# A change to a kernel

A Trainium2 kernel in raw Bass. Each change is traced through the code before it is run; then its result is given, and at the end why.

## The inputs

From the reference program:

~~~python
D_MODEL = 1024
BATCH = 1
SEQ = 512
DEPTH = 2
N_EVEN = (DEPTH + 1) // 2
N_ODD = DEPTH // 2
EPS = 1e-6
NEG_INF = -1e30
A_GROUPS = 4
A_GROUP_DIM = 128
A_CHUNK = 128
A_WIDTH = A_GROUPS * A_GROUP_DIM
B_HEADS = 8
B_KV_HEADS = 2
B_HEAD_DIM = 64
B_WIDTH = B_HEADS * B_HEAD_DIM
B_KV_WIDTH = B_KV_HEADS * B_HEAD_DIM
CMP_BLOCK = 32
CMP_STRIDE = 16
CMP_HIDDEN = 128
SLC_BLOCK = 64
SLC_TOPK = 16
WINDOW = 512
Q_BLOCK = 128
N_BRANCH = 3
MIX_WIDTH = A_WIDTH + B_WIDTH
EVEN_IN = 2 * A_WIDTH + B_WIDTH + 6 * B_KV_WIDTH + N_BRANCH * B_HEADS
EVEN_SPLITS = [int(c) for c in np.cumsum([A_WIDTH, A_WIDTH, B_WIDTH] + [B_KV_WIDTH] * 6)]
C_HEADS = 8
C_HEAD_DIM = 128
C_WIDTH = C_HEADS * C_HEAD_DIM
C_CHUNK = 64
ODD_IN = 4 * C_WIDTH
P_HEADS = 8
P_QDIM = 256
P_NKEYS = 128
P_TOPK = 16
P_EXPERTS = P_NKEYS * P_NKEYS
P_TOK_BLOCK = 128
kernel_name = "hybrid_gmlp_nsa_hgrn2_peer"
_drawn_inputs = setup_inputs
def setup_inputs(seed: int = 0) -> dict:
    key = jax.random.key(seed)
    ks = jax.random.split(key, 24)
    nrm = lambda k, shape, sc: jax.random.normal(k, shape, jnp.float32) * sc
    gain = lambda k, shape: 1.0 + 0.02 * jax.random.normal(k, shape, jnp.float32)
    return {
        "x": nrm(ks[0], (BATCH, SEQ, D_MODEL), 1.0),
        "norm_mix": gain(ks[1], (DEPTH, D_MODEL)),
        "norm_ffn": gain(ks[2], (DEPTH, D_MODEL)),
        "final_norm": gain(ks[3], (D_MODEL,)),
        "even_w_in": nrm(ks[4], (N_EVEN, D_MODEL, EVEN_IN), D_MODEL ** -0.5),
        "gmlp_ln_w": gain(ks[5], (N_EVEN, A_WIDTH)),
        "gmlp_w_s": nrm(ks[6], (N_EVEN, A_GROUPS, A_CHUNK, A_CHUNK), A_CHUNK ** -0.5),
        "gmlp_b_s": gain(ks[7], (N_EVEN, A_GROUPS, A_CHUNK)),
        "nsa_cmp_pos": nrm(ks[8], (N_EVEN, CMP_BLOCK, B_HEAD_DIM), 0.1),
        "nsa_ck_w1": nrm(ks[9], (N_EVEN, CMP_BLOCK * B_HEAD_DIM, CMP_HIDDEN), (CMP_BLOCK * B_HEAD_DIM) ** -0.5),
        "nsa_ck_w2": nrm(ks[10], (N_EVEN, CMP_HIDDEN, B_HEAD_DIM), CMP_HIDDEN ** -0.5),
        "nsa_cv_w1": nrm(ks[11], (N_EVEN, CMP_BLOCK * B_HEAD_DIM, CMP_HIDDEN), (CMP_BLOCK * B_HEAD_DIM) ** -0.5),
        "nsa_cv_w2": nrm(ks[12], (N_EVEN, CMP_HIDDEN, B_HEAD_DIM), CMP_HIDDEN ** -0.5),
        "even_w_out": nrm(ks[13], (N_EVEN, MIX_WIDTH, D_MODEL), MIX_WIDTH ** -0.5),
        "odd_w_in": nrm(ks[14], (N_ODD, D_MODEL, ODD_IN), D_MODEL ** -0.5),
        "hgrn_lower_bounds": nrm(ks[15], (DEPTH, C_WIDTH), 0.1),
        "hgrn_norm_w": gain(ks[16], (N_ODD, C_WIDTH)),
        "odd_w_out": nrm(ks[17], (N_ODD, C_WIDTH, D_MODEL), C_WIDTH ** -0.5),
        "peer_w_q": nrm(ks[18], (DEPTH, D_MODEL, P_HEADS * P_QDIM), D_MODEL ** -0.5),
        "peer_keys": nrm(ks[19], (DEPTH, P_HEADS, 2, P_NKEYS, P_QDIM // 2), (P_QDIM // 2) ** -0.5),
        "peer_u": nrm(ks[20], (DEPTH, P_EXPERTS, D_MODEL), D_MODEL ** -0.5),
        "peer_v": nrm(ks[21], (DEPTH, P_EXPERTS, D_MODEL), P_HEADS ** -0.5),
    }
def setup_inputs(seed=0):
    import zlib
    import numpy as np
    out = dict(_drawn_inputs(seed))
    spreads = {}
    factors = {'final_norm': 3.001, 'gmlp_ln_w': 2.728, 'hgrn_lower_bounds': 4.699, 'hgrn_norm_w': 3.397}
    for name, (base, spread) in spreads.items():
        noise = np.random.default_rng([zlib.crc32(name.encode()), seed]).standard_normal(out[name].shape)
        drawn = base * np.exp(spread * noise) if base else spread * noise
        out[name] = __import__('jax').numpy.asarray(drawn.astype(out[name].dtype))
    for name, factor in factors.items():
        out[name] = (out[name] * factor).astype(out[name].dtype)
    return out
~~~

## The kernel

This version passes the check below. Parts that the changes do not touch are left out, as marked.

~~~python
import concourse.bass as bass
from concourse import mybir
from contextlib import ExitStack
D_MODEL = 1024
SEQ = 512
DEPTH = 2
P = 128
TB = SEQ // P
KC = D_MODEL // P
EPS = 1e-6
NEG = -1e30
A_GROUPS = 4
# ... lines 13 to 21 left out
P_HEADS = 8
TOPK = 16
NKEYS = 128
ROW = 2 * D_MODEL
NBUF = 8
HALF = 2 * P
BLOCK = P_HEADS * TOPK
PHASE = 2 * BLOCK
SLOTS = DEPTH * TB * BLOCK
ALL_UNITS = SLOTS // TOPK
SLAB = (KC + 1) * HALF
WIDE = HALF + CMP_STRIDE
UNITS = 16
ATT = 102
HEADS_AT, HEAD_PACE = 20, 19
EVEN_AT = (-1000, 0)
# ... lines 38 to 44 left out
        self.sem = sem
    def at(self, n):
        return n + 1
class Chain:
    def __init__(self, eng, sem):
        self.eng, self.sem, self.n = eng, sem, 0
# ... lines 51 to 59 left out
    def reset(self):
        self.eng.sem_clear(self.sem)
        self.n = 0
def build(nc, x, wcol_mix, w_ffn, w_fin, w_even, ln_w, ws_t, b_s, pos, ck1, ck2, cv1, cv2, w_out_e,
# ... lines 64 to 70 left out
    with ExitStack() as ctx:
# ... lines 72 to 75 left out
        def event(name):
            return Event(sem(name))
# ... lines 78 to 99 left out
        RG = sb("region_g", [P, NBUF * ROW])
        RH = sb("region_h", [P, 4 * D_MODEL])
        RC = sb("region_c", [P, 5632])
        X = sb("x_res", [P, TB + 1, D_MODEL])
        ident_t = sb("ident", [P, P])
        ident = ident_t[:]
# ... lines 106 to 113 left out
        PS = ctx.enter_context(nc.psum_tensor("ps", [P, 8, 512], fp32))
# ... lines 115 to 117 left out
        hTh = ta(KC, HALF)
        headT = ta(C_HEADS, HALF)
        qTs = ta(2, HALF)
        dots = ta(2 * TOPK)
        gact = ta(2 * TOPK)
        wts = ta(2 * TOPK)
# ... lines 124 to 172 left out
        gath = carve(RG, 0, NBUF, ROW)
# ... lines 174 to 183 left out
        ring = tp(2 * P_HEADS, 2 * P)
# ... lines 185 to 202 left out
        pool_chain, dve_chain, act_chain = sem("pool_chain"), sem("dve_chain"), sem("act_chain")
# ... lines 204 to 208 left out
        lb_raw, lb_sig, masks_built = event("lb_raw"), event("lb_sig"), event("masks_built")
        n_ss, n_rs, n_xn, n_xT, n_hT = (event(n) for n in ("n_ss", "n_rs", "n_xn", "n_xT", "n_hT"))
        k_half, f_half, f_done, f_out, g_done, g_out = (event(n) for n in ("k_half", "f_half", "f_done", "f_out", "g_done", "g_out"))
        pos_set, hid_zero, c_half, hid_done, hid_out, cmp_done, cmp_out = (
            event(n) for n in ("pos_set", "hid_zero", "c_half", "hid_done", "hid_out", "cmp_done", "cmp_out"))
        cs_done, cz_ready, ce_ready, pc_ready = (event(n) for n in ("cs_done", "cz_ready", "ce_ready", "pc_ready"))
        v_half, v_done, v_out, u_half, u_done, u_out = (
            event(n) for n in ("v_half", "v_done", "v_out", "u_half", "u_done", "u_out"))
        ln_ss, ln_rs, ln_done, mix_done, a_ready, aT_done, aT_out = (
            event(n) for n in ("ln_ss", "ln_rs", "ln_done", "mix_done", "a_ready", "aT_done", "aT_out"))
        sc_done, z_ready, p_ready, coef_ready, ps_ready, pT_done, pT_out = (
            event(n) for n in ("sc_done", "z_ready", "p_ready", "coef_ready", "ps_ready", "pT_done", "pT_out"))
# ... lines 221 to 226 stand in the diff
            event(n) for n in ("qf_done", "ig_done", "sig_ready", "qg_free", "fg_ready", "lf_ready", "dd_ready",
                               "e_ready"))
        ke_ready, qe_ready, kd_ready, lv_done, lv_out, kdT_done, kdT_out, kv_done, s_ready = (
            event(n) for n in ("ke_ready", "qe_ready", "kd_ready", "lv_done", "lv_out", "kdT_done", "kdT_out",
                               "kv_done", "s_ready"))
        o_done, oss_ready, og_ready, ogT_done, ogT_out, pw_done, res_out = (
            event(n) for n in ("o_done", "oss_ready", "og_ready", "ogT_done", "ogT_out", "pw_done", "res_out"))
        pw_used = event("pw_used")
        routed, gexp_in, gexp_out = event("routed"), event("gexp_in"), event("gexp_out")
        dots_ready, w_ready, scaled_row = event("dots_ready"), event("w_ready"), event("scaled_row")
        slot_done, vd_done = event("slot_done"), event("vd_done")
        acc_out, f_ss, fin_done = event("acc_out"), event("f_ss"), event("fin_done")
        sumT_out, sum_back = event("sumT_out"), event("sum_back")
        gathered = [sem(f"gathered{i}") for i in range(NBUF)]
# ... lines 241 to 248 left out
            return ap.unsqueeze(len(shape)).broadcast_to(shape + [n])
        def bmid(ap, n):
            return ap.unsqueeze(1).broadcast_to([ap.shape[0], n, ap.shape[1]])
# ... lines 252 to 264 stand in the diff
                return 4 + bank if bank < 2 else bank
            return bank if o == 0 and bank < 2 else 2 + bank
        def rows_bank(job, t):
            return 6 if t or job > 1 else 4 * job
        def on_dve(s):
            return s % TOPK in (ATTENDED_ROWS if s in ATTENDED else DVE_ROWS[s // PHASE])
# ... lines 271 to 285 left out
        class Threads:
            def __init__(self, *gens):
                self.gens = [[next(g), g] for g in gens]
            def run(self, tick):
                while True:
                    due = [t for t in self.gens if t[0] is not None and t[0] <= tick]
                    if not due:
                        return
# ... lines 294 to 304 stand in the diff
        def even_slabs(q):
            out_ = [(("F", q, i), ((k_half, q), (f_done, 4 * q + 1), (f_half, q), (f_done, 4 * q + 3))[i])
                    for i in range(4)]
# ... lines 308 to 310 left out
            out_ += [(("U", q, i), ((u_half, q), (u_done, 2 * q + 1))[i]) for i in range(2)]
            return out_ + output_slabs(q)
        def output_slabs(o):
            return [(("O", o, j), (pw_used, 3 * o + j) if j < 3 else (pw_done, 4 * o + 3)) for j in range(4)]
        def routing_slabs(job, pair):
            n = P_HEADS * job + 2 * pair + 1
            return [(("R", job, pair, 0), (r_q, n)), (("R", job, pair, 1), (r_sc, n))]
        def odd_slabs(q):
            return [(("H", q, h, half_), (ig_done, C_HEADS * q + h)) for h in range(C_HEADS) for half_ in range(2)]
        first_order = even_slabs(0)
        F0, F1, F2, F3, G_, C0, C1, V0, V1, U0, U1, O0, O1, O2, O3 = even_slabs(1)
        R0 = [routing_slabs(0, pair) for pair in range(4)]
        order_ = [(*R0[0][0], 0), (*R0[0][1], 1), (*F0, 2), (*F1, 3), (*R0[1][0], 0), (*R0[1][1], 1), (*F2, 2),
# ... lines 324 to 326 left out
        for job in range(1, 4):
# ... lines 328 to 331 left out
            routes = [e for pair in range(4) for e in routing_slabs(job, pair)]
            order_ += [(*e, 4 if i % 4 == 2 else (place + i % 4 - i % 4 // 3) % 3) for i, e in enumerate(routes)]
        order_ = [(name, slot, user) for name, user, slot in order_]
        first_at = {name: i for i, (name, _) in enumerate(first_order)}
        slab_at = {name: i for i, (name, _, _) in enumerate(order_)}
# ... lines 337 to 345 left out
        def slab_of(*name):
            if name in first_at:
                return first_slabs[first_at[name] % 7]
            return slabs[order_[slab_at[name]][1]]
        def slab_there(eng, *name):
            if name in first_at:
                i = first_at[name]
                eng.wait_ge(first_in[i % 7], 16 * (i // 7 + 1))
            else:
                i = slab_at[name]
                eng.wait_ge(slab_in[order_[i][1]], slab_level[i])
        @block.sync
        def _(sp):
# ... lines 359 to 361 left out
            def dram_of(name):
# ... lines 363 to 379 left out
                _, job, pair, half_ = name
                return w_q[job // 2][:, 4 * half_:4 * half_ + 4, pair * 512:(pair + 1) * 512]
            def load(dst, name, there):
# ... lines 383 to 388 left out
                if name[0] == "R":
                    _, job, pair, half_ = name
# ... lines 391 to 443 left out
            sp.wait_ge(r_sc.sem, r_sc.at(4 * P_HEADS - 1))
# ... lines 445 to 450 left out
        def _(pool):
# ... lines 452 to 543 left out
            def mixers():
                yield from even_pieces(0)
                yield from even_pieces(1)
                yield from level_masks()
                for q in range(2):
                    yield from odd_pieces(q)
                yield from final_pieces()
            def routings():
# ... lines 552 to 571 stand in the diff
            a = nc.scalar
            link = Chain(act, act_chain)
            def even_pieces(q):
                t0 = EVEN_AT[q]
                if q == 0:
# ... lines 577 to 584 left out
                    for t in range(2):
                        yield t0 + 6 * t + 3
                        act.wait_ge(n_rs.sem, n_rs.at(t))
                        a.activation(XNr[2 - t], X[:, t, :], ACT.Copy, scale=est[:, t, 2:3]).then_inc(n_xn.sem, 1)
                spare = XNr[2]
                for t in range(2 * q):
# ... lines 591 to 597 left out
                    a.activation(spare, X[:, 2 * q + t, :], ACT.Copy, scale=est[:, t, 2:3]).then_inc(n_xn.sem, 1)
                for i in range(4):
# ... lines 600 to 608 left out
                    else:
                        bank = (6, 2)[i - 2]
# ... lines 611 to 634 left out
                a.activation(vcmp[:], PS[0:N_CMP, 7, 192:192 + 2 * HD], ACT.Copy).then_inc(cmp_out.sem, 1)
# ... lines 636 to 665 left out
            def gated_out(q, t):
                n = 2 * q + t
                act.wait_ge(aT_done.sem, aT_done.at(n))
                a.activation(headT[:, 0:4, t * P:(t + 1) * P], v3(PS[:, 7 - t, :], 4), ACT.Copy).then_inc(aT_out.sem, 1)
# ... lines 670 to 677 left out
            def scaled(q, u):
# ... lines 679 to 681 left out
                for br in range(2):
                    last = a.activation(zs[:, par, br, 0:nk], zs[:, par, br, 0:nk], ACT.Copy, scale=coef[:, par, br:br + 1])
                last.then_inc(ps_ready.sem, 1)
            def probabilities_out(q, u, br):
# ... lines 686 to 689 left out
                last = a.activation(pT[:, br, 0:nt, u % 2 * P:(u % 2 + 1) * P], v3(PS[:, 6, 0:nt * P], nt), ACT.Copy)
                last.then_inc(pT_out.sem, 1)
                if br == 1 and u % 2 == 1:
# ... lines 693 to 699 stand in the diff
            def transposed_rows(job, t):
                act.wait_ge(r_xT.sem, r_xT.at(2 * job + t))
                bank = rows_bank(job, t)
                a.activation(hTh[:, :, t * P:(t + 1) * P], PS[:, bank:bank + 2, :].rearrange("p a (b c) -> p (a b) c", b=4),
                             ACT.Copy).then_inc(r_hT.sem, 1)
            def routing_pieces(job):
                t0 = NORM_TICK[job]
                b0 = 2 * job
                for t in range(2):
                    yield t0 + NORM_GAP[job] * t
                    if job > 1 and t:
                        transposed_rows(job, 0)
# ... lines 712 to 734 stand in the diff
                a.activation(headT[:, h, :], PS[:, 7, HALF:2 * HALF], ACT.Copy, scale=hgcol[:, h:h + 1]
                             ).then_inc(ogT_out.sem, 1)
            def odd_pieces(q):
                s0 = PHASE * (q + 1)
                for t in range(2):
# ... lines 740 to 747 left out
                    a.activation(spare, X[:, 2 * q + t, :], ACT.Copy, scale=mst[:, t, 2:3]).then_inc(m_xn.sem, 1)
                for h in range(C_HEADS):
# ... lines 750 to 777 left out
                    a.activation(kdT, PS[:, 6, 0:HALF], ACT.Copy).then_inc(kdT_out.sem, 1)
# ... lines 779 to 791 left out
            def routings():
                for job in range(4):
                    yield from routing_pieces(job)
            def soft(n):
                act.wait_ge(gexp_in.sem, gexp_in.at(n))
                a.activation(gexp, best, ACT.Exp, bias=gstat[:, 0:1], accum_out=gstat[:, 1:2]).then_inc(gexp_out.sem, 1)
            def weigh(s):
                n, k = s // TOPK, s % TOPK
                c = (n % 2) * TOPK + k
# ... lines 801 to 804 left out
                i = a.activation(wts[:, c:c + 1], gact[:, c:c + 1], ACT.Copy, scale=gate[:, n % 2, k:k + 1])
                if on_dve(s):
                    i.then_inc(w_ready.sem, 1)
# ... lines 808 to 814 stand in the diff
                        if s == BLOCK * TURNED.stop:
                            act.wait_ge(sum_back.sem, sum_back.at(len(TURNED) - 1))
                        a.activation(diag[:, pe_n(s) % NBUF, :], ident, ACT.Copy, scale=wts[:, c:c + 1]
                                     ).then_inc(scaled_row.sem, 1)
            def final_squares(b):
                act.wait_ge(acc_out.sem, acc_out.at(TB + b))
                a.activation(headT.rearrange("p a b -> p (a b)")[:, 0:D_MODEL], X[:, b, :], ACT.Square, scale=1.0 / 32,
# ... lines 822 to 834 stand in the diff
                    final_squares(FINAL_SLOTS.index(s))
                if s % TOPK == TOPK - 1:
                    link.reset()
            threads.run(SLOTS)
            final_squares(TB - 1)
        @block.vector
        def _(dve):
            v = nc.vector
            link = Chain(dve, dve_chain)
            def even_pieces(q):
                t0 = EVEN_AT[q]
# ... lines 846 to 850 left out
                for t in range(2):
# ... lines 852 to 855 left out
                    v.tensor_tensor(hTe[:, :, t * P:(t + 1) * P], src.rearrange("p a (b c) -> p (a b) c", b=4),
                                    bc(wcol[:, 0, :], P), ALU.mult).then_inc(n_hT.sem, 1)
# ... lines 858 to 889 left out
                v.tensor_tensor(pc3, pc3, bc(csum[:], N_CMP), ALU.mult).then_inc(pc_ready.sem, 1)
                for t in range(2):
# ... lines 892 to 900 left out
                    v.tensor_reduce(mt, v3(gsq, 4), AXX, ALU.add).then_inc(ln_ss.sem, 1)
# ... lines 902 to 904 left out
                    v.tensor_tensor(v3(gvt, 4), v3(gvt, 4), bc(lnr[:, t, :], P), ALU.mult).then_inc(ln_done.sem, 1)
                for t in range(2):
# ... lines 907 to 910 left out
                    for gr in range(A_GROUPS):
                        cols = slice(gr * P, (gr + 1) * P)
                        last = v.scalar_tensor_tensor(gu[:, t, cols], PS[:, 7 - t, cols], bs_sb[:, gr:gr + 1], gu[:, t, cols],
                                                      ALU.add, ALU.mult)
                    last.then_inc(a_ready.sem, 1)
                for step in range(2, 4 * UNITS + 2, 2):
                    yield t0 + ATT + step
                    if step % 4 == 0:
# ... lines 919 to 924 stand in the diff
                nk = (2 * q + t + 1) * P
                dve.wait_ge(sc_done.sem, sc_done.at(n))
                after(dve, pT_done, 2 * (n - 2) + 1)
                z = zs[:, par, :, 0:nk]
                link(v.scalar_tensor_tensor(z, bmid(alibi[:, SEQ - nk:SEQ], 2), slope8(head_of(e, 2 * pair + c)),
                                            PS[:, 2:4, 0:nk], ALU.mult, ALU.add))
                link(v.tensor_reduce(nmax[:, par, :], z, AXX, ALU.max))
                v.tensor_scalar(nmax[:, par, :], nmax[:, par, :], -0.125, None, ALU.mult).then_inc(z_ready.sem, 1)
            def coefficients(q, u):
                n, par = UNITS * q + u, u % 2
                pair, t, e, c = unit(u)
                h = head_of(e, 2 * pair + c)
                dve.wait_ge(p_ready.sem, p_ready.at(n))
                link(v.reciprocal(coef[:, par, :], sums[:, par, :]))
                v.tensor_tensor(coef[:, par, :], coef[:, par, :], gates[:, 2 * q + t, 3 * h + 1:3 * h + 3], ALU.mult
                                ).then_inc(coef_ready.sem, 1)
            def added_out(o, bank):
                dve.wait_ge(pw_done.sem, pw_done.at(4 * o + bank))
                xs = X[:, 2 * (o % 2) + bank // 2, bank % 2 * 512:(bank % 2 + 1) * 512]
                v.tensor_tensor(xs, xs, PS[:, out_bank(o, bank), :], ALU.add).then_inc(res_out.sem, 1)
            def normed_rows(job, t):
# ... lines 946 to 948 left out
                v.scalar_tensor_tensor(XNr[b % 3], X[:, b % TB, :], rst[:, t, 1:2], wrow, ALU.mult, ALU.mult
                                       ).then_inc(r_xn.sem, 1)
            def routing_pieces(job):
# ... lines 952 to 957 stand in the diff
                b_ = bb.rearrange(halves, h=2, l=l)
                d_ = D[:, lev, :].rearrange(halves, h=2, l=l)
# ... lines 960 to 962 left out
            def queries_decayed(lev):
                l = 1 << lev
                d_ = D[:, lev, :].rearrange(halves, h=2, l=l)[:, :, 1, :]
                return v.tensor_tensor(d_, qs.rearrange(halves, h=2, l=l)[:, :, 1, :], d_, ALU.mult)
            def levels_out(n, pair):
                dve.wait_ge(lv_done.sem, lv_done.at(4 * n + pair))
                if pair:
                    after(dve, lv_out, 4 * n + pair - 1)
                if n == 0 and pair == 0:
                    dve.wait_ge(masks_built.sem, masks_built.at(0))
                for lev in (2 * pair, 2 * pair + 1):
# ... lines 974 to 976 left out
            def odd_pieces(q):
                s0 = PHASE * (q + 1)
                for t in range(2):
                    yield s0 + 6 * t + 5
                    dve.wait_ge(m_xT.sem, m_xT.at(2 * q + t))
                    v.tensor_tensor(hTh[:, :, t * P:(t + 1) * P], PS[:, 6:8, :].rearrange("p a (b c) -> p (a b) c", b=4),
                                    bc(wcol[:, 1, :], P), ALU.mult).then_inc(m_hT.sem, 1)
# ... lines 984 to 987 left out
                for h in range(C_HEADS):
# ... lines 989 to 995 left out
                    v.scalar_tensor_tensor(gs, gs, 1.0, gi[:, :, P:2 * P], ALU.add, ALU.mult).then_inc(qg_free.sem, 1)
# ... lines 997 to 1018 left out
                    v.tensor_tensor(qd, qs, eb, ALU.mult).then_inc(kd_ready.sem, 1)
# ... lines 1020 to 1029 left out
                    first, second = PS[:, 6, HALF:HALF + P], PS[:, 6, HALF + P:2 * HALF]
# ... lines 1031 to 1034 left out
                    else:
                        v.scalar_tensor_tensor(S0, carry[:, h, :], eb[:, P - 1:P], first, ALU.mult, ALU.add
# ... lines 1037 to 1040 left out
                    for t in range(2):
                        cols = slice(t * P, (t + 1) * P)
                        i = v.scalar_tensor_tensor(ob[:, cols], PS[:, 7, cols], ost[:, t:t + 1],
                                                   gsb[:, h % 2, cols],
                                                   ALU.mult, ALU.mult)
                    i.then_inc(og_ready.sem, 1)
                for bank in range(4):
                    yield head_tick(q, 7) + 26 + bank
                    added_out(2 + q, bank)
# ... lines 1050 to 1056 stand in the diff
                    yield from odd_pieces(q)
            def routings():
# ... lines 1059 to 1065 stand in the diff
                    link.need(m[p])
                    i = v.max_index(itop[:, p, 0:8], vtop[:, p, 0:8], s[:, p, :])
                link(i)
            def others(n):
                s = v3(ring[:, n % 16, :], 2)
# ... lines 1071 to 1087 left out
            def best_2():
                link(v.max(best[:, 8:16], cand2))
                link.mark(v.max_index(bpos[:, 8:16], best[:, 8:16], cand2))
                v.tensor_scalar(gstat[:, 0:1], best[:, 0:1], -1.0, None, ALU.mult).then_inc(gexp_in.sem, 1)
# ... lines 1092 to 1101 left out
            def gates_of(n):
# ... lines 1103 to 1110 left out
                v.tensor_scalar(gate[:, e, :], gexp, gstat[:, 2:3], None, ALU.mult).then_inc(routed.sem, 1)
            def early_ranking(n, step):
                if n >= ALL_UNITS:
                    return
                if step == 0:
                    first_best(n)
                if step == 1:
                    others(n)
                if step == 2:
                    second_best(n)
                if step == 3:
                    indices_as_floats()
            def late_ranking(n, step):
                if n >= ALL_UNITS:
                    return
                if step == 0:
                    sums_of_pairs()
                if step == 1:
                    best_1()
                if step == 2:
                    best_2()
                if step == 3:
                    places()
                if step in (4, 5):
# ... lines 1135 to 1145 stand in the diff
                n, k = s // TOPK, s % TOPK
# ... lines 1147 to 1153 stand in the diff
                v.tensor_copy(v3(sumT, 2), PS[:, 0:2, :]).then_inc(sumT_out.sem, 1)
            def block_out(b):
                if b in TURNED:
                    dve.wait_ge(sum_back.sem, sum_back.at(TURNED.index(b)))
# ... lines 1158 to 1160 left out
                xb = v3(X[:, b % TB, :], 2)
                v.tensor_tensor(xb, xb, PS[:, 0:2, :], ALU.add).then_inc(acc_out.sem, 1)
            def final_norm(b):
                dve.wait_ge(f_rs.sem, f_rs.at(b))
                dve.wait_ge(fin_in, 16)
                v.scalar_tensor_tensor(X[:, b, :], X[:, b, :], final_rstd[:, b:b + 1], wfin, ALU.mult, ALU.mult
# ... lines 1167 to 1179 stand in the diff
            for s in range(SLOTS):
                n, k = s // TOPK, s % TOPK
                dot_product(s)
                if s >= 2 and on_dve(s - 2):
                    row_added(s - 2)
                if s % BLOCK == 1 and s // BLOCK - 1 in TURNED:
# ... lines 1186 to 1192 stand in the diff
                threads.run(s)
                if s - 3 in FINAL_SLOTS:
                    final_norm(FINAL_SLOTS.index(s - 3))
                if k == TOPK - 1:
                    link.need(link.n)
                    link.reset()
            threads.run(SLOTS)
# ... lines 1200 to 1202 left out
        def _(pe):
            t = nc.tensor
            def even_pieces(q):
                t0 = EVEN_AT[q]
                for r in range(2):
                    yield t0 + 6 * r + 3
                    pe.wait_ge(n_xn.sem, n_xn.at(2 * q + r))
                    if q:
                        pe.wait_ge(r_hT.sem, r_hT.at(1))
# ... lines 1212 to 1214 left out
                for half_ in range(2):
                    W = slab_of("F", q, half_)[:, 0:KC * HALF].rearrange("p (c n) -> p c n", n=2 * HALF)
# ... lines 1217 to 1229 left out
                for half_ in range(2):
                    W = slab_of("F", q, 2 + half_)[:, 0:KC * HALF].rearrange("p (c n) -> p c n", n=2 * HALF)
# ... lines 1232 to 1243 left out
                W = slab_of("G", q)[:, 0:KC * 280].rearrange("p (c n) -> p c n", n=280)
# ... lines 1245 to 1254 left out
                for kv in range(2):
                    W = slab_of("C", q, kv)
# ... lines 1257 to 1335 left out
            def value_channels(q, i, part):
                slab_there(pe, "V", q, i)
                W = slab_of("V", q, i)[:, 0:KC * HALF].rearrange("p (c n) -> p c n", n=2 * HALF)
# ... lines 1339 to 1347 left out
            def gate_channels(q, i, part):
                slab_there(pe, "U", q, i)
                W = slab_of("U", q, i)[:, 0:KC * HALF].rearrange("p (c n) -> p c n", n=2 * HALF)
# ... lines 1351 to 1376 left out
            def scores(q, u):
                n = UNITS * q + u
                pair, r, e, c = unit(u)
# ... lines 1380 to 1399 left out
            def compressed_transposes(q, u):
                n = UNITS * q + u
                pair, r, e, _ = unit(u)
# ... lines 1403 to 1409 left out
            def values(q, u):
                n = UNITS * q + u
                pair, r, e, _ = unit(u)
# ... lines 1413 to 1415 left out
                if e == 0:
                    after(pe, pv_out, n // 4 - 1)
# ... lines 1418 to 1422 left out
            def row_transposes(src, done, bank=6):
                for c in range(KC):
                    i = t.transpose(PS[:, bank + c // 4, (c % 4) * P:(c % 4 + 1) * P], src[:, c * P:(c + 1) * P], ident)
# ... lines 1426 to 1432 stand in the diff
                    elif job > 1 and r:
                        pe.wait_ge(r_hT.sem, r_hT.at(2 * job))
                    elif job < 2:
                        pe.wait_ge(pv_out.sem, pv_out.at(4 * job + 3))
# ... lines 1437 to 1474 stand in the diff
                if part in (0, 2):
                    slab_there(pe, "H", q, h, part // 2)
# ... lines 1477 to 1481 left out
                for c in (2 * (part % 4), 2 * (part % 4) + 1):
                    if part < 8:
                        i = t.matmul(PS[:, 2, o * HALF:(o + 1) * HALF], W[:, c % 4, o * P:(o + 1) * P], hTh[:, c, :],
                                     start=c == 0, stop=c == KC - 1)
                    else:
                        i = t.matmul(PS[:, 3, o * HALF:(o + 1) * HALF], hTh[:, c, o * P:(o + 1) * P],
                                     W[:, c % 4, HALF:2 * HALF], start=c == 0, stop=c == KC - 1)
# ... lines 1489 to 1492 left out
            def output_piece(o, j, bank):
                slab_there(pe, "O", o, j)
                W = slab_of("O", o, j)[:, 0:2 * D_MODEL].rearrange("p (c n) -> p c n", n=D_MODEL)
                if o >= 2:
                    q = o - 2
                    pe.wait_ge(ogT_out.sem, ogT_out.at(C_HEADS * q + 2 * j + 1))
                    if bank < 2:
                        pe.wait_ge(qg_free.sem, qg_free.at(C_HEADS * q + 7))
                    else:
                        pe.wait_ge(lv_out.sem, lv_out.at(4 * (C_HEADS * q + 7) + bank))
                else:
# ... lines 1504 to 1510 stand in the diff
                        pe.wait_ge(scored.sem, scored.at(P_HEADS - 1))
                r, half_ = bank // 2, bank % 2
                for c in (2 * j, 2 * j + 1):
                    i = t.matmul(PS[:, out_bank(o, bank), :], headT[:, c, r * P:(r + 1) * P],
                                 W[:, c % 2, half_ * 512:(half_ + 1) * 512], start=c == 0, stop=c == C_HEADS - 1)
                if j == 3:
                    i.then_inc(pw_done.sem, 1)
                elif bank == 3:
                    i.then_inc(pw_used.sem, 1)
            def level_pair(q, n, pair):
                if n == C_HEADS * q and pair < 2:
                    pe.wait_ge(scored.sem, scored.at(P_HEADS * (q + 2) - 1))
                after(pe, lv_out, 4 * n + pair - 2)
                pe.wait_ge(ke_ready.sem, ke_ready.at(4 * n + pair))
                pe.wait_ge(qe_ready.sem, qe_ready.at(2 * n + pair // 2))
# ... lines 1526 to 1532 left out
            def odd_pieces(q):
                s0 = PHASE * (q + 1)
                for r in range(2):
                    yield s0 + 6 * r + 3
                    pe.wait_ge(m_xn.sem, m_xn.at(2 * q + r))
                    pe.wait_ge(r_hT.sem, r_hT.at(2 * (q + 1) + 1))
# ... lines 1539 to 1597 left out
            def mixers():
                for q in range(2):
                    yield from even_pieces(q)
                for q in range(2):
                    yield from odd_pieces(q)
            def routings():
                for job in range(4):
                    yield from routing_pieces(job)
            def row_product(s):
                b = s // BLOCK
                first = all(on_dve(r) for r in range(b * BLOCK, s))
                last = all(on_dve(r) for r in range(s + 1, (b + 1) * BLOCK))
                if first and b:
                    if b - 1 in TURNED:
                        sums_turned(b - 1)
                    after(pe, acc_out, b - 1)
                pe.wait_ge(scaled_row.sem, scaled_row.at(pe_n(s)))
# ... lines 1615 to 1627 stand in the diff
                pe.wait_ge(sumT_out.sem, sumT_out.at(TURNED.index(b)))
                for c in range(KC):
                    i = t.transpose(PS[:, c // 4, c % 4 * P:(c % 4 + 1) * P], sumT[:, c * P:(c + 1) * P], ident)
                i.then_inc(sum_back.sem, 1)
            pe.wait_ge(half_set, 1)
            threads = Threads(mixers(), routings())
            threads.run(-1)
            for s in range(SLOTS):
                threads.run(s)
                if not on_dve(s):
                    row_product(s)
            threads.run(SLOTS)
# ... lines 1640 to 1695 left out
~~~

## The check

Each version is built for the chip and then run in the instruction-level simulator with its race detector on. The run must end, and the outputs must be finite and agree with the reference within bounds. A version can fail by a data race, a semaphore race, a deadlock, NaN or inf, wrong values, a read of memory that it has not written, or a refusal by the build. The simulator fills memory that was never written with NaN and refuses most reads of bytes that still belong to an earlier tile.

## Change 1, to the kernel above

~~~diff
--- before.py
+++ after.py
@@ -221,6 +221,7 @@
         pcT_done, pcT_out, pv_done, pv_out = (event(n) for n in ("pcT_done", "pcT_out", "pv_done", "pv_out"))
         r_ss, r_xn, r_xT, r_hT, r_q, r_qo, r_sc, scored, ranked = (
             event(n) for n in ("r_ss", "r_xn", "r_xT", "r_hT", "r_q", "r_qo", "r_sc", "scored", "ranked"))
+        e_q, e_qo, e_sc, e_scored = (event(n) for n in ("e_q", "e_qo", "e_sc", "e_scored"))
         r_rs, o_rs, f_rs = event("r_rs"), event("o_rs"), event("f_rs")
         m_ss, m_rs, m_xn, m_xT, m_hT = (event(n) for n in ("m_ss", "m_rs", "m_xn", "m_xT", "m_hT"))
         qf_done, ig_done, sig_ready, qg_free, fg_ready, lf_ready, dd_ready, e_ready = (
@@ -252,13 +253,13 @@
         def v3(ap, a):
             return ap.rearrange("p (a b) -> p a b", a=a)
         def unit(u):
-            return u // 8, u // 4 % 2, u // 2 % 2, u % 2
+            return u // 4 % 2, u // 8, u // 2 % 2, u % 2
         def head_of(e, c):
             return 4 * e + c
         def slope8(h):
             return 8.0 * 2.0 ** -(h + 1)
         FIRST_OUT = {8: (0, 0), 10: (0, 1), 12: (0, 2), 14: (0, 3), 16: (1, 0), 18: (1, 1), 20: (1, 2), 24: (1, 3),
-                     28: (2, 0), 32: (2, 1), 44: (2, 2), 48: (2, 3), 58: (3, 0), 60: (3, 1)}
+                     28: (2, 0), 32: (2, 1), 40: (3, 0), 42: (3, 1), 58: (2, 2), 62: (2, 3)}
         SECOND_OUT = {14: (0, 0), 18: (0, 1), 22: (1, 0), 26: (1, 1), 34: (2, 0), 38: (2, 1), 58: (3, 0), 60: (3, 1)}
         def out_bank(o, bank):
             if o == 1:
@@ -294,11 +295,17 @@
                     first = min(due, key=lambda t: t[0])
                     first[0] = next(first[1], None)
         NORM_AT = HEADS_AT + 7 * HEAD_PACE + 30
-        NORM_TICK = (EVEN_AT[0] + ATT + 69, ATT + 70, PHASE + NORM_AT, 2 * PHASE + NORM_AT)
-        NORM_GAP = (6, 12, 4, 4)
+        EARLY = EVEN_AT[0] + ATT
+        NORM_TICK = (EARLY + 47, ATT + 70, PHASE + NORM_AT, 2 * PHASE + NORM_AT)
+        NORM_GAP = (28, 12, 4, 4)
+        FIRST_HEADS = (1, 0, 2, 3, 4, 5, 6, 7)
+        FREE_ROWS = 5
+        UNIT_1 = {2: (0,), 3: (1,), 4: (2, 3), 5: (4,), 6: (5,), 7: (6,), 8: (7,), 9: (8, 9), 10: (10,)}
+        def head_at(job, place_):
+            return place_ if job else FIRST_HEADS[place_]
         def route_tick(job, h):
             if job == 0:
-                return (-90, -60, 2, 14, 32, 44, 62, 74)[h]
+                return (-60, 0, 5, 14, 32, 44, 62, 74)[h]
             return NORM_TICK[job] + (22 if job == 1 else 9) + 7 * h - h % 2
         def head_tick(q, h):
             return PHASE * (q + 1) + HEADS_AT + HEAD_PACE * h
@@ -552,20 +559,24 @@
                 for job in range(4):
                     yield from routing_pieces(job)
             threads = Threads(mixers(), routings())
-            threads.run(-80)
-            pool.wait_ge(pw_done.sem, pw_done.at(3))
-            link.reset()
+            threads.run(EARLY + 60)
+            pool.wait_ge(pw_used.sem, pw_used.at(1))
             for s in range(SLOTS):
                 n, k = s // TOPK, s % TOPK
+                if s == FREE_ROWS:
+                    threads.run(-80)
+                    pool.wait_ge(pw_done.sem, pw_done.at(3))
+                    link.reset()
                 if k == 0:
                     pool.wait_ge(routed.sem, routed.at(n))
                 row_freed(pool, s - NBUF)
                 c = (n % 2) * TOPK + k
                 g.indirect_dma_start(
-                    out=gath[:, s % NBUF, :], out_offset=None, in_=uv[s // (2 * PHASE)],
+                    out=gath[:, (s + 1) % NBUF, :], out_offset=None, in_=uv[s // (2 * PHASE)],
                     in_offset=bass.IndirectOffsetOnAxis(ap=experts[:, c:c + 1], axis=0),
-                ).then_inc(gathered[s % NBUF], 16)
-                threads.run(s - NBUF)
+                ).then_inc(gathered[(s + 1) % NBUF], 16)
+                if s >= FREE_ROWS:
+                    threads.run(s - NBUF)
             threads.run(SLOTS)
         @block.scalar
         def _(act):
@@ -693,7 +704,7 @@
                     act.wait_ge(pcT_done.sem, pcT_done.at(n // 2))
                     a.activation(pcT, PS[0:N_CMP, 7, HALF:2 * HALF], ACT.Copy).then_inc(pcT_out.sem, 1)
             def heads_out(q, group):
-                pair, t = group // 2, group % 2
+                t, pair = group // 2, group % 2
                 act.wait_ge(pv_done.sem, pv_done.at(8 * q + 2 * group + 1))
                 a.activation(headT[:, 4 + 2 * pair:6 + 2 * pair, t * P:(t + 1) * P], v3(PS[:, 7, 0:HALF], 2), ACT.Copy
                              ).then_inc(pv_out.sem, 1)
@@ -712,23 +723,37 @@
                     act.wait_ge(res_out.sem, res_out.at(4 * job + (3 if job > 1 else 2 * t + 1)))
                     a.activation(XNr[(b0 + t) % 3], X[:, (b0 + t) % TB, :], ACT.Square, scale=1.0 / 32,
                                  accum_out=rst[:, t, 0:1]).then_inc(r_ss.sem, 1)
-                if job < 2:
-                    if job:
-                        act.wait_ge(pw_done.sem, pw_done.at(7))
+                    if job == 0 and t == 0:
+                        yield from first_head_out()
+                if job == 1:
+                    act.wait_ge(pw_done.sem, pw_done.at(7))
                     transposed_rows(job, 0)
-                yield t0 + NORM_GAP[job] + (2, 7, 4, 4)[job]
+                yield t0 + NORM_GAP[job] + (3, 7, 4, 4)[job]
                 transposed_rows(job, 1)
-                for h in range(P_HEADS):
-                    n = P_HEADS * job + h
-                    yield route_tick(job, h) + 5
+                for i in range(P_HEADS):
+                    n, h = P_HEADS * job + i, head_at(job, i)
+                    t1 = 1 if job == 0 and h == 0 else 0
+                    yield route_tick(job, i) + 5
                     act.wait_ge(r_q.sem, r_q.at(n))
                     after(act, r_sc, n - 1)
-                    a.activation(qTs, v3(PS[:, 4, :], 2), ACT.Copy).then_inc(r_qo.sem, 1)
-                    yield route_tick(job, h) + 7
+                    a.activation(qTs[:, :, t1 * P:HALF], v3(PS[:, 4, :], 2)[:, :, t1 * P:HALF], ACT.Copy
+                                 ).then_inc(r_qo.sem, 1)
+                    yield route_tick(job, i) + 7
                     act.wait_ge(r_sc.sem, r_sc.at(n))
                     after(act, ranked, 16 * (job - 1) + 8 + h)
-                    a.activation(ring.rearrange("p (t h) s -> p t h s", t=2)[:, :, h, :], v3(PS[:, 5, :], 2),
-                                 ACT.Copy).then_inc(scored.sem, 1)
+                    a.activation(ring.rearrange("p (t h) s -> p t h s", t=2)[:, t1:2, h, :],
+                                 v3(PS[:, 5, :], 2)[:, t1:2, :], ACT.Copy).then_inc(scored.sem, 1)
+            def first_head_out():
+                yield EARLY + 51.5
+                transposed_rows(0, 0)
+                yield EARLY + 56.5
+                act.wait_ge(e_q.sem, e_q.at(0))
+                a.activation(qTs[:, :, 0:P], v3(PS[:, 2, HALF:2 * HALF], 2), ACT.Copy).then_inc(e_qo.sem, 1)
+                yield EARLY + 59
+                act.wait_ge(e_sc.sem, e_sc.at(0))
+                a.activation(ring[:, 0, :], PS[:, 3, HALF:2 * HALF], ACT.Copy).then_inc(e_scored.sem, 1)
+                yield EARLY + 66
+                soft(0)
             def head_out(q, h):
                 n = C_HEADS * q + h
                 act.wait_ge(ogT_done.sem, ogT_done.at(n))
@@ -808,7 +833,7 @@
                 else:
                     link(i)
                     if s // BLOCK in TURNED:
-                        v_ = gath[:, s % NBUF, D_MODEL:ROW]
+                        v_ = gath[:, (s + 1) % NBUF, D_MODEL:ROW]
                         a.activation(v_, v_, ACT.Copy, scale=wts[:, c:c + 1]).then_inc(scaled_row.sem, 1)
                     else:
                         after(act, slot_done, pe_n(s) - NBUF)
@@ -822,13 +847,11 @@
                              accum_out=final_ss[:, b:b + 1]).then_inc(f_ss.sem, 1)
             act.wait_ge(half_set, 1)
             threads = Threads(mixers(), routings())
-            threads.run(-80)
-            soft(0)
             threads.run(-1)
             link.reset()
             for s in range(SLOTS):
                 weigh(s)
-                if s % TOPK == 3 and s // TOPK + 1 < ALL_UNITS:
+                if s == (s // TOPK) * TOPK + (3 if s > TOPK else 8) and s // TOPK + 1 < ALL_UNITS:
                     soft(s // TOPK + 1)
                 threads.run(s)
                 if s in FINAL_SLOTS:
@@ -919,6 +942,9 @@
                         coefficients(q, step // 4 - 1)
                     else:
                         biased(q, step // 4)
+                    if q == 0 and step == 46:
+                        added_out(0, 0)
+                        added_out(0, 1)
             def biased(q, u):
                 n, par = UNITS * q + u, u % 2
                 pair, t, e, c = unit(u)
@@ -952,6 +978,10 @@
                 for t in range(2):
                     yield NORM_TICK[job] + NORM_GAP[job] * t + 2 + 3 * (job == 1)
                     normed_rows(job, t)
+                    if job == 0 and t == 0:
+                        for step, d in enumerate((60.2, 60.4, 62.2, 62.4, 64.2, 64.4, 64.6, 66.2, 66.3, 66.4, 66.5)):
+                            yield EARLY + d
+                            ranking(0, step)
             halves = "p (b h l) -> p b h l"
             def distance(lev):
                 l = 1 << lev
@@ -1050,7 +1080,7 @@
             def mixers():
                 for q in range(2):
                     yield from even_pieces(q)
-                    for bank in range(4):
+                    for bank in range(0 if q else 2, 4):
                         yield EVEN_AT[q] + ATT + (65 if bank < 2 else 76 if q else 72) + bank
                         added_out(q, bank)
                 for q in range(2):
@@ -1059,7 +1089,11 @@
                 for job in range(4):
                     yield from routing_pieces(job)
             def first_best(n):
-                dve.wait_ge(scored.sem, scored.at(P_HEADS * (n // 16) + n % P_HEADS))
+                if n:
+                    at = n % P_HEADS if n > 15 else FIRST_HEADS.index(n % P_HEADS)
+                    dve.wait_ge(scored.sem, scored.at(P_HEADS * (n // 16) + at))
+                else:
+                    dve.wait_ge(e_scored.sem, e_scored.at(0))
                 s = v3(ring[:, n % 16, :], 2)
                 m = [link.mark(v.max(vtop[:, p, 0:8], s[:, p, :])) for p in range(2)]
                 for p in range(2):
@@ -1135,11 +1169,16 @@
                     looked_up(step - 4)
                 if step == 6:
                     gates_of(n)
+            def ranking(n, step):
+                if step < 4:
+                    early_ranking(n, step)
+                else:
+                    late_ranking(n, step - 4)
             def dot_product(s):
                 n, k = s // TOPK, s % TOPK
                 c = (n % 2) * TOPK + k
-                dve.wait_ge(gathered[s % NBUF], 16 * (s // NBUF + 1))
-                u_ = gath[:, s % NBUF, 0:D_MODEL]
+                dve.wait_ge(gathered[(s + 1) % NBUF], 16 * (s // NBUF + 1))
+                u_ = gath[:, (s + 1) % NBUF, 0:D_MODEL]
                 v.tensor_tensor_reduce(out=u_, in0=u_, in1=XNr[n // P_HEADS % 3], scale=1.0, scalar=0.0, op0=ALU.mult,
                                        op1=ALU.add, accum_out=dots[:, c:c + 1]).then_inc(dots_ready.sem, 1)
             def row_added(s):
@@ -1147,7 +1186,7 @@
                 c, xb = (n % 2) * TOPK + k, X[:, n // P_HEADS % TB, :]
                 dve.wait_ge(w_ready.sem, w_ready.at(dve_n(s)))
                 after(dve, vd_done, dve_n(s) - 1)
-                v.scalar_tensor_tensor(xb, gath[:, s % NBUF, D_MODEL:ROW], wts[:, c:c + 1], xb, ALU.mult, ALU.add
+                v.scalar_tensor_tensor(xb, gath[:, (s + 1) % NBUF, D_MODEL:ROW], wts[:, c:c + 1], xb, ALU.mult, ALU.add
                                        ).then_inc(vd_done.sem, 1)
             def sums_out(b):
                 after(dve, slot_done, pe_n(BLOCK * (b + 1) - 1))
@@ -1167,13 +1206,6 @@
                                        ).then_inc(fin_done.sem, 1)
             dve.wait_ge(half_set, 1)
             threads = Threads(mixers(), routings())
-            threads.run(-80)
-            for step in range(4):
-                early_ranking(0, step)
-            for step in range(7):
-                late_ranking(0, step)
-            for step in range(4):
-                early_ranking(1, step)
             threads.run(-1)
             link.need(link.n)
             link.reset()
@@ -1186,7 +1218,10 @@
                     sums_out(s // BLOCK - 1)
                 if s > BLOCK and s % BLOCK == (2 if s // BLOCK - 1 in TURNED else 1):
                     block_out(s // BLOCK - 1)
-                if k < 7:
+                if n == 0:
+                    for step in UNIT_1.get(k, ()):
+                        ranking(1, step)
+                elif k < 7:
                     late_ranking(n + 1, k)
                 if k >= 12:
                     early_ranking(n + 2, k - 12)
@@ -1426,7 +1461,7 @@
                 i.then_inc(done.sem, 1)
             def routing_pieces(job):
                 for r in range(2):
-                    yield NORM_TICK[job] + (NORM_GAP[job] * r + 2 + 4 * (job == 1) if job else 6 + 3 * r)
+                    yield NORM_TICK[job] + NORM_GAP[job] * r + (3.5, 6, 2, 2)[job]
                     pe.wait_ge(r_xn.sem, r_xn.at(2 * job + r))
                     if job < 2 and r == 0:
                         pe.wait_ge(res_out.sem, res_out.at(4 * job + 1))
@@ -1437,38 +1472,61 @@
                     else:
                         pe.wait_ge(ogT_out.sem, ogT_out.at(C_HEADS * (job - 2) + 7))
                     row_transposes(XNr[(2 * job + r) % 3], r_xT, rows_bank(job, r))
-                for h in range(P_HEADS):
-                    n = P_HEADS * job + h
+                    if job == 0 and r == 0:
+                        yield from first_head()
+                for at in range(P_HEADS):
+                    n, h = P_HEADS * job + at, head_at(job, at)
+                    t1 = 1 if job == 0 and h == 0 else 0
                     W = [slab_of("R", job, h // 2, half_)[:, 0:KC * HALF].rearrange("p (c n) -> p c n", n=2 * HALF)
                          for half_ in range(2)]
                     K = slab_of("R", job, h // 2, h % 2)[:, KC * HALF:SLAB]
                     for part in range(4):
-                        yield route_tick(job, h) + part
+                        yield route_tick(job, at) + part
                         if part < 2:
                             slab_there(pe, "R", job, h // 2, part)
                         if part == 0:
                             pe.wait_ge(r_hT.sem, r_hT.at(2 * job + 1))
-                            if h:
+                            if at:
                                 after(pe, r_qo, n - 1)
                             else:
                                 pe.wait_ge(res_out.sem, res_out.at(4 * job + 2))
                         p = part // 2
                         for c in range(4 * (part % 2), 4 * (part % 2) + 4):
-                            i = t.matmul(PS[:, 4, p * HALF:(p + 1) * HALF], W[c // 4][:, c % 4, h % 2 * HALF + p * P:h % 2 * HALF + (p + 1) * P],
-                                         hTh[:, c, :], start=c == 0, stop=c == KC - 1)
+                            i = t.matmul(PS[:, 4, p * HALF + t1 * P:(p + 1) * HALF],
+                                         W[c // 4][:, c % 4, h % 2 * HALF + p * P:h % 2 * HALF + (p + 1) * P],
+                                         hTh[:, c, t1 * P:HALF], start=c == 0, stop=c == KC - 1)
                     i.then_inc(r_q.sem, 1)
-                    yield route_tick(job, h) + 5
+                    yield route_tick(job, at) + 5
                     pe.wait_ge(r_qo.sem, r_qo.at(n))
-                    if h:
+                    if at:
                         after(pe, scored, n - 1)
                     else:
                         pe.wait_ge(res_out.sem, res_out.at(4 * job + 3))
-                    for r in range(2):
+                    for r in range(t1, 2):
                         for p in range(2):
                             i = t.matmul(PS[:, 5, r * HALF + p * P:r * HALF + (p + 1) * P],
                                          qTs[:, p, r * P:(r + 1) * P], K[:, p * P:(p + 1) * P],
                                          start=True, stop=True)
                     i.then_inc(r_sc.sem, 1)
+            def first_head():
+                W = [slab_of("R", 0, 0, half_)[:, 0:KC * HALF].rearrange("p (c n) -> p c n", n=2 * HALF)
+                     for half_ in range(2)]
+                K = slab_of("R", 0, 0, 0)[:, KC * HALF:SLAB]
+                for p in range(2):
+                    yield EARLY + (52.5, 55)[p]
+                    slab_there(pe, "R", 0, 0, 0)
+                    slab_there(pe, "R", 0, 0, 1)
+                    pe.wait_ge(r_hT.sem, r_hT.at(0))
+                    for c in range(KC):
+                        i = t.matmul(PS[:, 2, HALF + p * P:HALF + (p + 1) * P], W[c // 4][:, c % 4, p * P:(p + 1) * P],
+                                     hTh[:, c, 0:P], start=c == 0, stop=c == KC - 1)
+                i.then_inc(e_q.sem, 1)
+                yield EARLY + 57
+                pe.wait_ge(e_qo.sem, e_qo.at(0))
+                for p in range(2):
+                    i = t.matmul(PS[:, 3, HALF + p * P:HALF + (p + 1) * P], qTs[:, p, 0:P], K[:, p * P:(p + 1) * P],
+                                 start=True, stop=True)
+                i.then_inc(e_sc.sem, 1)
             def projections(q, h, part):
                 n = C_HEADS * q + h
                 W = slab_of("H", q, h, part % 4 // 2)[:, 0:KC * 256].rearrange("p (c n) -> p c n", n=512)
@@ -1504,7 +1562,7 @@
                     if j < 2:
                         pe.wait_ge(aT_out.sem, aT_out.at(2 * o + 1))
                     else:
-                        pe.wait_ge(pv_out.sem, pv_out.at(4 * o + 2 * (j - 2) + bank // 2))
+                        pe.wait_ge(pv_out.sem, pv_out.at(4 * o + 2 * (bank // 2) + j - 2))
                     if o and bank >= 2:
                         pe.wait_ge(z_ready.sem, z_ready.at(2 * UNITS - 1))
                     elif o:
@@ -1615,13 +1673,13 @@
                 if b not in TURNED:
                     for j in range(2):
                         i = t.matmul(PS[:, j, :], diag[:, pe_n(s) % NBUF, :],
-                                     gath[:, s % NBUF, D_MODEL + j * 512:D_MODEL + (j + 1) * 512], start=first,
+                                     gath[:, (s + 1) % NBUF, D_MODEL + j * 512:D_MODEL + (j + 1) * 512], start=first,
                                      stop=last)
                     i.then_inc(slot_done.sem, 1)
                     return
                 for c in range(KC):
                     i = t.matmul(PS[:, c // 4, c % 4 * P:(c % 4 + 1) * P],
-                                 gath[:, s % NBUF, D_MODEL + c * P:D_MODEL + (c + 1) * P], ident,
+                                 gath[:, (s + 1) % NBUF, D_MODEL + c * P:D_MODEL + (c + 1) * P], ident,
                                  start=first and c % 4 == 0, stop=last, is_transpose=True, skip_group_check=True)
                 i.then_inc(slot_done.sem, 1)
             def sums_turned(b):
~~~

### Trace

1. Hunks in order.
- Events e_q, e_qo, e_sc, e_scored are added.
- `unit` swaps pair and row block. FIRST_OUT moves (3,0),(3,1) to steps 40, 42 and (2,2),(2,3) to 58, 62.
- NORM_TICK[0] becomes EARLY+47 with gap 28. FIRST_HEADS=(1,0,2,…) reorders job 0, and its route ticks become -60, 0, 5, ….
- Pool issues five gathers early; rows use slot (s+1)%8.
- ACT: `heads_out` is relabelled, routing uses t1, and `first_head_out` is new (PS banks 2, 3 columns 256:512, ring[:,0,:]).
- ACT: the row slot shifts, and soft(0) and soft(1) move.
- DVE: added_out(0,0) and (0,1) move to step 46, unit 0 ranking to EARLY+60.2..66.5, unit 1 ranking to k=2..10. `first_best` gets new levels, and the row slot shifts.
- PE: `first_head` is new, heads run in the new order, the pv_out index changes, and the row slot shifts.

2. `unit`, `heads_out` and the pv_out wait. Groups of four units now run (t=0,pair 0), (0,1), (1,0), (1,1). `t, pair = group // 2, group % 2` matches this. For output bank 0, j=3 the wait is `pv_out.at(4*o + 0 + 1)`, group 1, which is pair 1 of block 0. For bank 3, j=2 it is at(2), group 2. Each level names the group that wrote headT for that c and r, so this is consistent.

3. FIRST_OUT. Bank 0 runs j=0,1,2,3 at 8, 16, 28, 40 and bank 1 at 10, 18, 32, 42. Banks 2 and 3 do j=2 at 58 and 62. pw_done still counts banks in order 0, 1, (2, 3), and added_out(0,1) waits pw_done.at(1)=2. pw_used rises at bank 3, for j=0 at step 14 and j=1 at step 24, so the levels keep their meaning. ACT's res_out.at(1)=2 is met by the two adds at step 46.

4. Early gathers: do rows 1..5 overlap a live first slab? The first order has 15 slabs over 7 slots, so O0 is in slot 4, O1 in 5, O2 in 6, O3 in 0. The placing of `first_slabs` is left out. If they lie in RG at pitch SLAB=9*256=2304, O3 reads columns 0..2047 (row 0), O1 ends at 11520+2048=13568, and O2 starts at 13824. Rows 1..5 cover 2048..12287, which touch neither O2 nor O3. `pool.wait_ge(pw_used.sem, pw_used.at(1))` covers O0 and O1. Row 6 (s=5) waits for pw_done.at(3). That fits, subject to the unseen carve.

5. Slot shift. Gather, dot, DVE add, ACT scale and both PE forms all use (s+1)%8. The semaphore index shifts with them, and the level 16*(s//8+1) still counts uses of one slot: s=7 uses slot 0 at level 16, and s=15 uses it at 32. Consistent. Every (s+1) user was altered in a printed line.

6. Unit 0 ranking. `first_best(0)` waits e_scored, then reads ring[:,0,:], which is t=0, h=0. The later copy for head 0 has t1=1 and writes only `[:, t1:2, h, :]`, ring row 8. Neither half overwrites the other. ACT's soft(0) at EARLY+66 waits gexp_in, set by ranking step 6 at EARLY+64.6, and gates follow at 66.5. No cycle shows there. Pool's pieces between EARLY+60 and -80 now sit behind the gathers, and their lines are left out.

7. Unit 1 ranking. Head 1 is place 0, so scored.at(0) is met around tick -53. soft(1) at s=8 follows `best_2` at k=6, and gates at k=10 come after it. For s=16..23 the test asks 16+3, so s=19. The sequence holds.

8. Heads reordered: do the slab releases still follow the last reads? `routing_slabs(0, 0)` is unchanged: n=1, half 0 is released by `(r_q, n)`, half 1 by `(r_sc, n)`. The readers are W from both halves and `K = slab_of("R", job, h // 2, h % 2)[:, KC*HALF:SLAB]`. So head 0's K lies in half 0 and head 1's K in half 1.

9. Before the change, place 0 was head 0. Its score matmuls read half 0's K before head 1's query matmuls, and MATMULs complete in program order, as the Trainium skill's TensorE page states. r_q reaching 2 therefore covered that read. Half 1's K was covered by r_sc reaching 2.

10. After it, place 0 is head 1 (tick -60), whose K is half 1. Place 1 is head 0 with t1=1: query parts at ticks 0..3, where the last `i.then_inc(r_q.sem, 1)` takes r_q to 2. At tick 5 PE waits r_qo, then runs `qTs[:, p, r*P:(r+1)*P], K[:, p*P:(p+1)*P]` for r=1, reading columns 2048..2303 of half 0. That read now lies after the increment that releases half 0.

11. Who overwrites it? `order_` puts R0[0][0] in slot 0, R0[0][1] in slot 1, F0 in 2, F1 in 3, then `(*R0[1][0], 0)`, again slot 0. The release of its predecessor is r_q.at(1)=2. Head 2's K, read from `slab_of("R",0,1,0)[:, KC*HALF:SLAB]`, must come into the same columns. Does a later wait hold the load for r_sc? Only half 1 carries r_sc. The body of `load` is left out, so a separate wait around the key part cannot be seen; the printed release gives none. SP may issue that DMA as soon as r_q is 2, while ACT still copies qTs and PE reaches tick 5 only after further row work. The DMA write of K and the PE read of head 0's K have no ordering. The early `first_head` read of the same K is safe, being ahead on PE.

12. `first_head` in banks 2 and 3. Block-0 scores use nk=128 columns and block-1 scores 256, so columns 256:512 are disjoint in bytes. ACT's copy of bank 2 at EARLY+56.5 may still coincide with PE writing scores in the same bank; the `scores` waits are left out, so this remains a second possible bank conflict.

13. Weighing. Slot shift, gathers, ranking levels and softmax placement are consistent on the printed lines. The first fault is the release of slab R(0,0,0) by r_q=2 ahead of head 0's block-1 score matmul, which still reads its keys. It is present on every schedule as an unordered DMA write against a PE read. The forecast is a data race; wrong values for head 0 would follow from the same cause.

Verdict before the run: it fails with a data race (chance of passing: 10 in 100).

### Result

The version failed with a data race.

~~~text
PsumBankConflict: PSUM bank conflict (core 0): PE WRITE(ps) and the earlier DVE READ(ps) both use PSUM bank 2, partitions 0-31, and nothing orders them: the earlier instruction is DVE instruction #116 and engine PE is only synchronized with DVE instructions through #115.
Prior Instruction I-13013 : DVE TensorScalarPtr wait:S[pT_done]>=24 out=[dt.float32@region_a_set+12640:[[18784, 128], [512, 2], [1, 256]]] in=[dt.float32@alibi_set+256:[[512, 128], [0, 2], [1, 256]], 0.5, dt.float32@ps_set+1024:[[4096, 128], [512, 2], [1, 256]]] op0=AluOpType.mult reverse0=False op1=AluOpType.add reverse1=False apply_transpose=False is_tensor_scalar_addr=False is_scalar_tensor_tensor=True is_tensor_tensor_scan=False negate_second_output=False  update:S[dve_chain]++1
Current Instruction I-20675 :  PE Matmult wait:S[r_hT]>=1 out=[dt.float32@ps_set+1280:[[4096, 128], [1, 128]]] in=[dt.float32@region_a_set+6912:[[18784, 128], [1, 128]], dt.float32@region_a_set:[[18784, 128], [1, 128]]] start_tensor_calc=True stop_tensor_calc=False tile_size=(128, 128) tile_position=(0, 0) 
~~~

## Trying a fix

The DVE line, n=13 by `pT_done>=24` = 2*(13-2)+2, is `biased` reading columns 0:256 of banks 2 and 3. The PE line is `first_head`, p=0: ps offset 1280 = bank 2, column 256. It waits only for `r_hT`, not for that read. Step 12 suspected the shared bank for ACT and PE; disjoint columns do not help. Bank 3 and both ACT copies have the same slip. The new head needs banks that attention leaves alone. Banks 0 and 1 suit it: `added_out` has emptied them, and `r_hT` covers the copy of the transposed rows. A `z_ready` wait alone would leave the ACT copies beside later scores. Step 11's release is a separate slip of the head order: slab R(0,0,0) must wait for `r_sc`.

~~~diff
--- before.py
+++ after.py
@@ -322,5 +322,5 @@
         def routing_slabs(job, pair):
             n = P_HEADS * job + 2 * pair + 1
-            return [(("R", job, pair, 0), (r_q, n)), (("R", job, pair, 1), (r_sc, n))]
+            return [(("R", job, pair, 0), (r_q if job or pair else r_sc, n)), (("R", job, pair, 1), (r_sc, n))]
         def odd_slabs(q):
             return [(("H", q, h, half_), (ig_done, C_HEADS * q + h)) for h in range(C_HEADS) for half_ in range(2)]
@@ -749,8 +749,8 @@
                 yield EARLY + 56.5
                 act.wait_ge(e_q.sem, e_q.at(0))
-                a.activation(qTs[:, :, 0:P], v3(PS[:, 2, HALF:2 * HALF], 2), ACT.Copy).then_inc(e_qo.sem, 1)
+                a.activation(qTs[:, :, 0:P], v3(PS[:, 0, 0:HALF], 2), ACT.Copy).then_inc(e_qo.sem, 1)
                 yield EARLY + 59
                 act.wait_ge(e_sc.sem, e_sc.at(0))
-                a.activation(ring[:, 0, :], PS[:, 3, HALF:2 * HALF], ACT.Copy).then_inc(e_scored.sem, 1)
+                a.activation(ring[:, 0, :], PS[:, 1, 0:HALF], ACT.Copy).then_inc(e_scored.sem, 1)
                 yield EARLY + 66
                 soft(0)
@@ -1519,5 +1519,5 @@
                     pe.wait_ge(r_hT.sem, r_hT.at(0))
                     for c in range(KC):
-                        i = t.matmul(PS[:, 2, HALF + p * P:HALF + (p + 1) * P], W[c // 4][:, c % 4, p * P:(p + 1) * P],
+                        i = t.matmul(PS[:, 0, p * P:(p + 1) * P], W[c // 4][:, c % 4, p * P:(p + 1) * P],
                                      hTh[:, c, 0:P], start=c == 0, stop=c == KC - 1)
                 i.then_inc(e_q.sem, 1)
@@ -1525,5 +1525,5 @@
                 pe.wait_ge(e_qo.sem, e_qo.at(0))
                 for p in range(2):
-                    i = t.matmul(PS[:, 3, HALF + p * P:HALF + (p + 1) * P], qTs[:, p, 0:P], K[:, p * P:(p + 1) * P],
+                    i = t.matmul(PS[:, 1, p * P:(p + 1) * P], qTs[:, p, 0:P], K[:, p * P:(p + 1) * P],
                                  start=True, stop=True)
                 i.then_inc(e_sc.sem, 1)
~~~

PE writes banks 0 and 1 only after `res_out` and `r_hT` cover their readers; the ACT copies precede `r_hT.at(1)` and `scaled_row`, on which the next printed users wait. The slab release adds no new level, since half 1 already waits for `r_sc` 2. A left-out user of banks 0 and 1 looks unlikely, as the old output sums filled them in these ticks. The early gathers and the Pool order remain the main risk. Chance of passing: 71 in 100.

The patched version passed the check.

The pass confirms that banks 0 and 1 serve `first_head`; no chip ran it. It cures the bank fault with the early head kept. No run tested the `routing_slabs` edit alone. That edit holds the whole next load into that slot, weights and keys, until after head 0's block-1 score step; half 1 could now wait for `r_q`. The level n=13 and the remark on a `z_ready` wait alone rested on the left-out `after` and `scores` waits.

## Why change 1 failed

The checker counts bank and partitions, so disjoint columns of one bank still need an order between two engines. Before the change no `first_head` existed: in these ticks PE wrote banks 2 and 3 likely only in `scores`, whose waits are left out.

The slab release has its own rule: it must follow the last read of every part of the slab, keys included. Head 0's keys used to be read before head 1's queries on PE, so `r_q` sufficed; the new head order ended that. No run reached this fault.

A chip is at risk too: the Trainium skill's PSUM page says TensorE writing while VectorE reads one bank and quadrant raises `PSUM_COLLISION`, disjoint columns included, when they overlap in time.

The trace in hindsight. The forecast was right, but by a wrong cause. Step 13's "The first fault is the release of slab R(0,0,0)" is false: the run stopped at PE against DVE in bank 2. Step 12 came nearest, yet paired ACT's copy with PE's score writes and missed `biased`.

The slab fault of steps 8 to 11 is likely real, though `load` is left out and no run showed it. In the patched version both halves wait for `r_sc`.

Step 7's "`best_2` at k=6" is false: UNIT_1 puts ranking step 6 at k=7, still before `soft` at s=8. Its "For s=16..23 the test asks 16+3" fails at s=16, which asks 24; harmless. Step 4 rested on an unseen carve.

To carry over. When a new matmul borrows unused columns of a PSUM bank, list every other engine's access to that bank and quadrant and find the wait that orders each; disjoint columns do not help. When work is reordered, recheck which event really follows the last read of each released buffer.
